# A change to a kernel

A Trainium2 kernel in raw Bass. Each change is traced through the code before it is run; then its result is given, and at the end why.

## The inputs

From the reference program:

~~~python
D_MODEL = 2048
BATCH = 1
SEQ = 256
DEPTH = 1
CHUNK = 64
Q_BLOCK = 128
MIX_WIDTH = D_MODEL
EPS = 1e-6
MLA_HEADS = 8
MLA_Q_LORA = 512
MLA_KV_LORA = 256
MLA_NOPE = 128
MLA_ROPE = 64
MLA_V = 128
ROPE_BASE = 10000.0
SB_HEADS = 8
SB_DIM = 64
FOX_HEADS = 8
FOX_DIM = 64
IN_SIZES = (MLA_Q_LORA, MLA_KV_LORA, MLA_ROPE, 3 * SB_HEADS * SB_DIM, 3 * FOX_HEADS * FOX_DIM, FOX_HEADS)
IN_WIDTH = MLA_Q_LORA + MLA_KV_LORA + MLA_ROPE + 3 * SB_HEADS * SB_DIM + 3 * FOX_HEADS * FOX_DIM + FOX_HEADS
OUT_SIZES = (MLA_HEADS * MLA_V, SB_HEADS * SB_DIM, FOX_HEADS * FOX_DIM)
D_FF = 4 * D_MODEL
kernel_name = 'hybrid_mla_stickbreak_fox_block'
_drawn_inputs = setup_inputs
def setup_inputs(seed: int = 0) -> dict:
    key = jax.random.key(seed)
    ks = jax.random.split(key, 20)
    n = jax.random.normal
    f32 = jnp.float32
    L, D = DEPTH, D_MODEL
    return {
        'x': n(ks[0], (BATCH, SEQ, D), f32),
        'c': n(ks[1], (BATCH, D), f32),
        'w_ada': n(ks[2], (L, D, 6 * D), f32) * (0.5 * D ** -0.5),
        'b_ada': n(ks[3], (L, 6 * D), f32) * 0.01,
        'norm_mix': 1.0 + 0.02 * n(ks[4], (L, D), f32),
        'w_in': n(ks[5], (L, D, IN_WIDTH), f32) * D ** -0.5,
        'q_norm': 1.0 + 0.02 * n(ks[6], (L, MLA_Q_LORA), f32),
        'w_uq': n(ks[7], (L, MLA_Q_LORA, MLA_HEADS * (MLA_NOPE + MLA_ROPE)), f32) * MLA_Q_LORA ** -0.5,
        'kv_norm': 1.0 + 0.02 * n(ks[8], (L, MLA_KV_LORA), f32),
        'w_ukv': n(ks[9], (L, MLA_KV_LORA, MLA_HEADS * (MLA_NOPE + MLA_V)), f32) * MLA_KV_LORA ** -0.5,
        'b_forget': 0.1 * n(ks[10], (L, FOX_HEADS), f32),
        'out_norm': 1.0 + 0.02 * n(ks[11], (L, MIX_WIDTH), f32),
        'w_out': n(ks[12], (L, MIX_WIDTH, D), f32) * MIX_WIDTH ** -0.5,
        'norm_ffn': 1.0 + 0.02 * n(ks[13], (L, D), f32),
        'w_ff1': n(ks[14], (L, D, D_FF), f32) * D ** -0.5,
        'w_ff2': n(ks[15], (L, D_FF, D), f32) * D_FF ** -0.5,
        'final_norm': 1.0 + 0.02 * n(ks[16], (D,), f32),
    }
def setup_inputs(seed=0):
    import zlib
    import numpy as np
    out = dict(_drawn_inputs(seed))
    spreads = {}
    factors = {'b_ada': 2.997,
     'norm_mix': 8.0,
     'q_norm': 8.0,
     'kv_norm': 8.0,
     'b_forget': 8.0,
     'out_norm': 21.845,
     'norm_ffn': 16.76,
     'final_norm': 24.563}
    for name, (base, spread) in spreads.items():
        noise = np.random.default_rng([zlib.crc32(name.encode()), seed]).standard_normal(out[name].shape)
        drawn = base * np.exp(spread * noise) if base else spread * noise
        out[name] = __import__('jax').numpy.asarray(drawn.astype(out[name].dtype))
    for name, factor in factors.items():
        out[name] = (out[name] * factor).astype(out[name].dtype)
    return out
~~~

## The kernel

This version passes the check below. Parts that the changes do not touch are left out, as marked.

~~~python
from contextlib import ExitStack
import numpy as np
import concourse.bass as bass
from concourse import mybir
P = 128
D, S, FF = 2048, 256, 8192
EPS = 1e-6
KT = D // P
H, QL, KVL, NOPE, ROPE, VD = 8, 512, 256, 128, 64, 128
DH = 64
CHUNK, ROPE_BASE = 64, 10000.0
MASKED = -1e30
BW = 512
UK = 2
UC = UK * BW
RING = 4
LAG = RING
AHEAD = LAG + RING
U_IN = 8 * (KT // UK)
U_UQ, U_UKV = 3 * (QL // P // UK), 4 * (KVL // P // UK)
U_LAT = U_UQ + U_UKV
LAT_ENDS = [1, 3, 5, 6, 7, 8, 9]
U_OUT = (D // BW) * (KT // UK)
HALF = FF // 2 // P
U_FF1 = (FF // 2 // BW) * (KT // UK)
U_FF2 = (D // BW) * (HALF // UK)
B_LAT = U_IN
B_OUT = B_LAT + U_LAT
B_FF = B_OUT + U_OUT
UNITS = B_FF + 2 * (U_FF1 + U_FF2)
ADA = 4
SH_A, SC_A, G_A, SH_M, SC_M, G_M = range(6)
QT = KT // 4
QC = KT
A_GA, A_SHM, A_SCM, A_GM, A_END = 64, 96, 128, 160, 192
def ada_of(a):
    pair, side, half = a // 4, a % 2, a % 4 // 2
    if a < A_GA:
        return (SC_A, SH_A)[side], pair, half
    return (G_A, SH_M, SC_M, G_M)[a // 32 - 2], pair % 8 * 2 + side, half
USE_XS = 0
USE_IN = 1
USE_LSTAT = 33
USE_LAT = 34
USE_ROT, USE_VM, USE_VS = 41, 42, 43
USE_OT = 44
USE_OUT = 46
USE_FFN = 50
USE_FF1A, USE_FF2A, USE_FF1B, USE_FF2B, USE_END = 51, 59, 63, 71, 75
READY = {use: n + 1 for n, use in enumerate((
    USE_XS, USE_LSTAT, USE_ROT, USE_VM, USE_VS, USE_OT, USE_OT + 1, USE_FFN, USE_END))}
R_MIX, R_CQ, R_CKV, R_O, R_FFN = 0, 8, 10, 11, 19
C_C, C_B, C_MIX, C_FFN, C_OUT, C_FIN, C_QN, C_KVN, C_BF, C_ONE = np.cumsum(
    [0, D // P, 6 * KT, KT, KT, KT, KT, QL // P, KVL // P, 1]).tolist()
C_END = C_ONE + P
K_ID, K_ROT, K_COS, K_SIN, K_FOX, K_SB, K_MLA, K_SEG, K_SEL = np.cumsum(
    [0, P, P, S, S, 3 * P, 3 * P, 3 * P, 3 * P]).tolist()
K_END = K_SEL + H
F32, F32R = mybir.dt.float32, mybir.dt.float32r
ALU, ACT, AX = mybir.AluOpType, mybir.ActivationFunctionType, mybir.AxisListType
SB, ML, FX, HEADS = 0, 1, 2, 3 * H
def kind(i):
    return i % 3
def place(i):
    return (0, 2, 1)[kind(i)] * H + i // 3
def width(i):
    return VD if kind(i) == ML else DH
def softmaxes(i):
    return i - (i + 2) // 3
SCORE, MASK, SOFT, STICK, WEIGH, TURN, COPY, MIX, READ, SUM = range(10)
STEPS = HEADS + SUM
ZM = WEIGH - MASK + 1
T_CQ, T_CKV, T_KR, T_F, T_SB, T_FX = 0, 4, 6, 7, 8, 20
def hybrid_block(nc, xt_in, cols_in, consts_in, w_ada, weights, c_row, out):
    ctx = ExitStack()
    with ctx:
        def sb(name, shape, dt=F32, at=ctx):
            return at.enter_context(nc.sbuf_tensor(name, shape, dt))
        def sem(name):
            return ctx.enter_context(nc.semaphore(name))
        raw = sb("raw", [P, RING, UK, BW])
        w_hi = sb("w_hi", [P, RING, UK, BW], F32R)
        w_lo = sb("w_lo", [P, RING, UK, BW], F32R)
        xT = sb("xT", [P, KT, S])
        ada = sb("ada", [P, ADA, D // 2])
        c_rep = sb("c_rep", [P, D])
        tmp = sb("tmp", [P, 4, S])
# ... lines 88 to 111 left out
        with ExitStack() as r:
            pT = sb("pT", [P, 32, S], F32, r)
            consts = sb("consts", [P, K_END], F32, r)
            v_mla = sb("v_mla", [P, 2, H * VD], F32, r)
            o_tok1 = sb("o_tok1", [P, D], F32, r)
            with ExitStack() as v:
                lat = sb("lat", [P, 6, 2, S], F32R, v)
            zm = sb("zm", [P, ZM, 3 * P], F32, r)
            el = sb("el", [P, 2, 3 * P], F32, r)
            stick = sb("stick", [P, 2, 3 * P], F32, r)
        act = sb("act", [P, HALF, 2, S], F32R)
        ssq = sb("ssq", [P, 4, S])
        sq = sb("sq", [P, 4, S])
        v_sb = pT[:, T_CQ:T_CQ + 4, :].rearrange("p a b -> p (a b)").rearrange("p (t n) -> p t n", t=2)
        v_fx = pT[:, T_SB + 8:T_SB + 12, :].rearrange("p a b -> p (a b)").rearrange("p (t n) -> p t n", t=2)
        o_tok = [o_tok0, o_tok1]
        rope_raw = tmp
        ones = cols[:, C_ONE:C_ONE + P]
        ident = consts[:, K_ID:K_ID + P]
        def scratch(t):
            return t[:, :, :].rearrange("p a b -> p (a b)")
        probs = [scratch(tmp)[:, i * 384:i * 384 + 384] for i in range(2)]
        probsT = [scratch(tmp2)[:, i * 384:i * 384 + 384] for i in range(2)]
        osq = [scratch(t)[:, 768:1024] for t in (tmp, tmp2)]
        ps = [ctx.enter_context(nc.psum_tensor(f"ps{i}", [P, 4, 512], F32)) for i in range(2)]
        ld_cols, ld_x, ld_const, ld_out = sem("ld_cols"), sem("ld_x"), sem("ld_const"), sem("ld_out")
        raw_full = [sem(f"raw_full{i}") for i in range(RING)]
        ada_full = [sem(f"ada_full{i}") for i in range(ADA)]
        hi_done = sem("hi_done")
        lo_done = sem("lo_done")
        unit_used = sem("unit_used")
        psum_ready = sem("psum_ready")
        psum_free = sem("psum_free")
        ada_done = sem("ada_done")
        silu_step = sem("silu_step")
        c_saved, c_spread = sem("c_saved"), sem("c_spread")
        one_added = sem("one_added")
        gain_ready = sem("gain_ready")
        zeroed = sem("zeroed")
        x_new = sem("x_new")
        sq_done = sem("sq_done")
        ssq_done = sem("ssq_done")
        mean_done, root_done, rstd_ready = sem("mean_done"), sem("root_done"), sem("rstd_ready")
        t_ready = sem("t_ready")
        op_hi, op_lo = sem("op_hi"), sem("op_lo")
        relu_done, relu2, squared = sem("relu_done"), sem("relu2"), sem("squared")
        act_hi, act_lo = sem("act_hi"), sem("act_lo")
        cq_summed = sem("cq_summed")
        part_done = sem("part_done")
        rope_term, rope_done = sem("rope_term"), sem("rope_done")
        v_copied = sem("v_copied")
        forget_step = sem("forget_step")
        neg_f_ready = sem("neg_f_ready")
        fox_filled = sem("fox_filled")
        fox_b_ready = sem("fox_b_ready")
        q_scaled = sem("q_scaled")
        scores_done = sem("scores_done")
        masked = sem("masked")
        max_done = sem("max_done")
        abs_done, exp_done, ln_done = sem("abs_done"), sem("exp_done"), sem("ln_done")
        softplus_done, stick_done, log_p_done = sem("softplus_done"), sem("stick_done"), sem("log_p_done")
        probs_ready, probs_turned, probs_copied = sem("probs_ready"), sem("probs_turned"), sem("probs_copied")
        out_ready = sem("out_ready")
        inverse_done = sem("inverse_done")
        out_read, out_squared, out_summed = sem("out_read"), sem("out_squared"), sem("out_summed")
        normed_vec, normed_pool = sem("normed_vec"), sem("normed_pool")
        result_ready = sem("result_ready")
        block = ctx.enter_context(nc.Block())
        def set_of(use):
            return ps[use % 2][:, 0:2, :].rearrange("p b (h t) -> p (b h) t", h=2)
        def scaled(n):
            return n - 8 if n >= R_FFN else n
        def head_col(i):
            return VD * (i // 3) if kind(i) == ML else H * VD + DH * place(i)
        @block.sync
        def _(sp):
            def load_unit(u):
                slot = u % RING
                if u >= RING:
                    sp.wait_ge(lo_done, u - RING + 1)
                sp.dma_start(raw[:, slot, :, :].rearrange("p k n -> p (k n)"),
                             weights[u, :, :]).then_inc(raw_full[slot], 16)
            def load_ada(a):
                slot = a % ADA
                if a >= ADA:
                    sp.wait_ge(ada_done, a - ADA + 1)
                sp.dma_start(ada[:, slot, :], w_ada[a, :, :]).then_inc(ada_full[slot], 16)
            sp.dma_start(cols[:, :], cols_in).then_inc(ld_cols, 16)
            load_ada(0)
            sp.dma_start(xT[:, :, :].rearrange("p k t -> p (k t)"), xt_in).then_inc(ld_x, 16)
            load_ada(1)
            load_ada(2)
            for a in range(3, ADA):
                load_ada(a)
            for u in range(RING):
                load_unit(u)
            for a in range(8):
                load_ada(a + ADA)
            load_unit(RING)
            load_unit(RING + 1)
            for a in range(8, 12):
                load_ada(a + ADA)
            load_unit(RING + 2)
            load_unit(RING + 3)
            for a in range(12, 16):
                load_ada(a + ADA)
            for q in range(4):
                if q == 3:
                    sp.dma_start(consts[:, :], consts_in).then_inc(ld_const, 16)
                for b in range(8):
                    load_unit(QC * q + AHEAD + 2 * b)
                    load_unit(QC * q + AHEAD + 2 * b + 1)
                    for a in range(2):
                        load_ada(16 * (q + 1) + 2 * b + a + ADA)
            loaded = AHEAD
            for n in range(7):
                for u in range(loaded, LAT_ENDS[n] + 1 + AHEAD):
                    load_unit(B_LAT + u)
                loaded = LAT_ENDS[n] + 1 + AHEAD
                for a in range(2):
                    load_ada(A_GA + 16 + 2 * n + a + ADA)
            for a in range(A_GA + 30, A_SCM):
                load_ada(a + ADA)
            for j in range(U_OUT):
                load_unit(B_OUT + AHEAD + j)
                load_ada(A_SCM + j + ADA)
            for j in range(UNITS - B_FF - AHEAD):
                load_unit(B_FF + AHEAD + j)
                if j % 2 == 1 and A_GM + j // 2 + ADA < A_END:
                    load_ada(A_GM + j // 2 + ADA)
            for j in range(4):
                sp.wait_ge(result_ready, 4 * j + 4)
                src = (tmp, tmp2, sq, ssq)[j]
                sp.dma_start(out[:, 4 * j * S:(4 * j + 4) * S], scratch(src)).then_inc(ld_out, 16)
            sp.wait_ge(ld_out, 64)
        @block.scalar
        def _(sc):
            def hi(u0, step, it, j):
                slot = (u0 + j) % RING
                sc.wait_ge(raw_full[slot], 16 * ((u0 + j) // RING + 1) + (16 * step // RING) * it)
                if u0 + j >= RING:
                    sc.wait_ge(unit_used, u0 + j - RING + 1 + step * it)
                sc.activation(w_hi[:, slot, :, :], raw[:, slot, :, :], ACT.Copy).then_inc(hi_done, 1)
            def square(blocks, it, blk, added):
                sc.wait_ge(x_new, 4 * blocks + 8 * it)
                sc.wait_ge(ssq_done, added)
                sc.activation(sq[:, :, :], xT[:, blk:blk + 4, :], ACT.Square).then_inc(sq_done, 1)
            def square_tiles(blocks, added):
                sc.wait_ge(ssq_done, added)
                for n in range(4):
                    sc.wait_ge(x_new, 4 * blocks - 3 + n)
                    sc.activation(sq[:, n, :], xT[:, KT - 4 + n, :], ACT.Square).then_inc(sq_done, 1)
            def root(n, halves=1):
                sc.wait_ge(mean_done, n)
                sc.activation(rstd[:, 0:halves, :], rstd[:, 0:halves, :], ACT.Sqrt).then_inc(root_done, 1)
            def operand_hi(n, dst, bias):
                sc.wait_ge(t_ready, scaled(n) + 1)
                t = tmp[:, 2 * (n % 2):2 * (n % 2) + 2, :]
                if bias is None:
                    sc.activation(dst[:, :, 0, :], t, ACT.Copy).then_inc(op_hi, 1)
                else:
                    sc.activation(dst[:, 0, 0, :], t[:, 0, :], ACT.Identity, bias=bias[:, 0:1])
                    sc.activation(dst[:, 1, 0, :], t[:, 1, :], ACT.Identity, bias=bias[:, 1:2]).then_inc(op_hi, 1)
            sc.wait_ge(ld_cols, 16)
            sc.activation(c_act[:, :], cols[:, C_C:C_C + KT], ACT.Exp, scale=-1.0).then_inc(silu_step, 1)
            sc.wait_ge(silu_step, 4)
            sc.dma_start(c_row.rearrange("(p j) -> p j", p=P), c_act[:, :]).then_inc(c_saved, 16)
            sc.wait_ge(c_saved, 16)
            sc.dma_start(c_rep[:, :], c_row.unsqueeze(0).to_broadcast([P, D])).then_inc(c_spread, 16)
            sc.wait_ge(ld_x, 16)
            for b in range(4):
                if b:
                    sc.wait_ge(ssq_done, b)
                sc.activation(sq[:, :, :], xT[:, 4 * b:4 * b + 4, :], ACT.Square).then_inc(sq_done, 1)
            for j in range(RING):
                hi(0, 0, 0, j)
            root(1)
            def mix_hi(j):
                sc.wait_ge(ada_done, 8 * j + 8)
                operand_hi(R_MIX + j, hT[:, 2 * j:2 * j + 2, :, :], mod[:, SH_A, 2 * j:2 * j + 2])
            mix_hi(0)
            mix_hi(1)
            for q in range(4):
                for b in range(8):
                    hi(QC * q + LAG, 0, 0, 2 * b)
                    hi(QC * q + LAG, 0, 0, 2 * b + 1)
                    if q < 3 and b == 4:
                        mix_hi(2 * q + 2)
                if q < 3:
                    mix_hi(2 * q + 3)
            sc.wait_ge(part_done, 32)
            for i, n in ((0, 4), (1, 2)):
                if i:
                    sc.wait_ge(cq_summed, 1)
                sc.activation(tmp2[:, 0:n, :], pT[:, T_CQ + 4 * i:T_CQ + 4 * i + n, :],
                              ACT.Square).then_inc(sq_done, 1)
            root(2, halves=2)
            for n in range(3):
                operand_hi(R_CQ + n, lat[:, 2 * n:2 * n + 2, :, :], None)
            fx = foxB[0:H, 0, :]
            fl = foxB[0:H, 1, :]
            sc.wait_ge(forget_step, 1)
            sc.activation(fl, fx, ACT.Abs).then_inc(forget_step, 1)
            sc.wait_ge(forget_step, 2)
            sc.activation(fl, fl, ACT.Exp, scale=-1.0).then_inc(forget_step, 1)
            sc.wait_ge(forget_step, 3)
            sc.activation(fl, fl, ACT.Ln, bias=cols[0:H, C_ONE:C_ONE + 1]).then_inc(forget_step, 1)
            sc.wait_ge(forget_step, 6)
            sc.activation(foxG[32:32 + H, :], foxA[0:H, :], ACT.Copy, scale=-1.0).then_inc(neg_f_ready, 1)
            for n, e in enumerate(LAT_ENDS):
                for u in range(LAG if n == 0 else LAT_ENDS[n - 1] + 1 + LAG, e + 1 + LAG):
                    hi(B_LAT, 0, 0, u)
            sc.wait_ge(psum_ready, READY[USE_VM])
            sc.activation(v_mla[:, 0, :], ps[USE_VM % 2][:, 0:2, :].rearrange("p a b -> p (a b)"),
# ... lines 326 to 328 left out
            def soft_parts(i):
                n = i // 3
                e = el[:, n % 2, :]
                sc.wait_ge(masked, i + 1)
                if n >= 2:
                    sc.wait_ge(stick_done, n - 1)
                sc.activation(e, zm[:, i % ZM, :], ACT.Abs).then_inc(abs_done, 1)
                sc.wait_ge(abs_done, n + 1)
                sc.activation(e, e, ACT.Exp, scale=-1.0).then_inc(exp_done, 1)
                sc.wait_ge(exp_done, n + 1)
                sc.activation(e, e, ACT.Ln, bias=cols[:, C_ONE:C_ONE + 1]).then_inc(ln_done, 1)
            def weights_of(i):
                p = probs[i % 2]
                if i >= 2:
                    sc.wait_ge(probs_turned, i - 1)
                if kind(i) == SB:
                    sc.wait_ge(log_p_done, i // 3 + 1)
                    sc.activation(p, zm[:, i % ZM, :], ACT.Exp).then_inc(probs_ready, 1)
                else:
                    sc.wait_ge(max_done, 2 * softmaxes(i) + 2)
                    sc.activation(p[:, 0:P], zm[:, i % ZM, 0:P], ACT.Exp, bias=mx[:, place(i), 0:1],
                                  accum_out=row[:, place(i), 0:1])
                    sc.activation(p[:, P:3 * P], zm[:, i % ZM, P:3 * P], ACT.Exp, bias=mx[:, place(i), 1:2],
                                  accum_out=row[:, place(i), 1:2]).then_inc(probs_ready, 1)
            def copy_pt(i):
                sc.wait_ge(probs_turned, i + 1)
                if i >= 2:
                    sc.wait_ge(out_ready, i - 1)
                sc.activation(probsT[i % 2], ps[0][:, 2 + i % 2, 0:3 * P], ACT.Copy).then_inc(probs_copied, 1)
            for t in range(STEPS):
                if 0 <= t - SOFT < HEADS and kind(t - SOFT) == SB:
                    soft_parts(t - SOFT)
                if 0 <= t - WEIGH < HEADS:
                    weights_of(t - WEIGH)
                if 0 <= t - COPY < HEADS:
                    copy_pt(t - COPY)
            sc.wait_ge(mean_done, 3)
            sc.activation(hss[:, :, :], hss[:, :, :], ACT.Sqrt).then_inc(root_done, 1)
            for j in range(8):
                use = USE_OT + j // 4
                if j % 4 == 0:
                    sc.wait_ge(psum_ready, READY[use])
                for k in range(2):
                    c = C_OUT + 2 * j + k
                    ins = sc.activation(hT[:, 2 * j + k, 0, :], ps[use % 2][:, j % 4, k * S:(k + 1) * S],
                                        ACT.Copy, scale=cols[:, c:c + 1])
                ins.then_inc(op_hi, 1)
            for b in range(4):
                for j in range(8):
                    hi(B_OUT + LAG, 0, 0, 8 * b + j)
                if b < 3:
                    square(b + 1, 0, 4 * b, 4 + b)
            square_tiles(4, 7)
            root(4)
            for j in range(8):
                if j == 0:
                    sc.wait_ge(ada_done, A_SCM)
                operand_hi(R_FFN + j, hT[:, 2 * j:2 * j + 2, :, :], mod[:, SH_M, 2 * j:2 * j + 2])
            for half in range(2):
                base = B_FF + half * (U_FF1 + U_FF2)
                use1 = (USE_FF1A, USE_FF1B)[half]
                for it in range(4):
                    for b in range(2):
                        for j in range(8):
                            hi(base + LAG, 16, it, 8 * b + j)
                        sc.wait_ge(unit_used, base + 8 * b + 8 + 16 * it)
                        sc.wait_ge(squared, 8 * half + b + 2 * it)
                        sc.activation(tmp[:, :, :], set_of(use1 + b + 2 * it), ACT.Relu).then_inc(relu_done, 1)
                        sc.wait_ge(relu2, 8 * half + b + 1 + 2 * it)
                        sc.activation(act[:, 4 * b + 8 * it:4 * b + 8 * it + 4, 0, :], tmp2[:, :, :],
                                      ACT.Copy).then_inc(act_hi, 1)
                def down(it, last=False):
                    for b in range(2):
                        for j in range(16):
                            if not (last and b == 1 and j >= 16 - LAG):
                                hi(base + U_FF1 + LAG, 32, it, 16 * b + j)
                        if last and b == 1:
                            square_tiles(12, 10)
                        elif half == 1:
                            square(8 + b + 1, it, 4 * b + 8 * it, 7 + b + 2 * it)
                if half == 0:
                    for it in range(2):
                        down(it)
                else:
                    down(0)
                    down(1, last=True)
            root(5)
        @block.gpsimd
        def _(gp):
            def add_squares(n):
                gp.wait_ge(sq_done, n)
                gp.tensor_tensor(ssq[:, :, :], ssq[:, :, :], sq[:, :, :], ALU.add).then_inc(ssq_done, 1)
            gp.memset(ssq[:, :, :], 0.0).then_inc(zeroed, 1)
            gp.wait_ge(zeroed, 1)
            for b in range(4):
                add_squares(b + 1)
            gp.wait_ge(part_done, 32)
            gp.memset(foxA[:, :], 0.0).then_inc(fox_filled, 1)
            gp.memset(foxG[:, :], 0.0).then_inc(fox_filled, 1)
            gp.wait_ge(fox_filled, 2)
            gp.memset(foxA[32:32 + H, :], 1.0).then_inc(fox_filled, 1)
            gp.wait_ge(fox_filled, 3)
            gp.memset(foxG[0:H, :], 1.0).then_inc(fox_filled, 1)
            gp.wait_ge(fox_filled, 4)
            def stick_weight(i):
                gp.wait_ge(stick_done, i // 3 + 1)
                z = zm[:, i % ZM, :]
                gp.tensor_tensor(z, z, stick[:, i // 3 % 2, :], ALU.subtract).then_inc(log_p_done, 1)
            def fox_operand(i):
                n = i // 3
                if n >= 2:
                    gp.wait_ge(scores_done, i - 5)
                gp.tensor_scalar(foxB[:, n % 2, :], foxG[:, :], consts[:, K_SEL + n:K_SEL + n + 1], None,
                                 ALU.mult).then_inc(fox_b_ready, 1)
            def out_square(i):
                d = width(i)
                gp.wait_ge(out_read, i + 1)
                if i >= 2:
                    gp.wait_ge(out_summed, i - 1)
                for q in range(2):
                    o = o_tok[q][:, head_col(i):head_col(i) + d]
                    ins = gp.tensor_tensor(osq[i % 2][:, q * d:q * d + d], o, o, ALU.mult)
                ins.then_inc(out_squared, 1)
            gp.wait_ge(neg_f_ready, 1)
            for t in range(STEPS):
                if t + 2 < HEADS and kind(t + 2) == FX:
                    fox_operand(t + 2)
                if 0 <= t - STICK < HEADS and kind(t - STICK) == SB:
                    stick_weight(t - STICK)
                if 0 <= t - READ < HEADS:
                    out_square(t - READ)
            gp.wait_ge(inverse_done, 2 * H + 1)
            o = o_tok[1][:, H * VD:].rearrange("p (h d) -> p h d", d=DH)
            gp.tensor_tensor(o, o, hss[:, 0:2 * H, 1].unsqueeze(2).to_broadcast([P, 2 * H, DH]),
                             ALU.mult).then_inc(normed_pool, 1)
            gp.memset(ssq[:, :, :], 0.0).then_inc(zeroed, 1)
            gp.wait_ge(zeroed, 2)
            for b in range(3):
                add_squares(6 + b + 1)
            gp.wait_ge(psum_ready, READY[USE_FFN])
            gp.memset(ssq[:, :, :], 0.0).then_inc(zeroed, 1)
            gp.wait_ge(zeroed, 3)
            for b in range(3):
                add_squares(13 + b + 1)
        @block.vector
        def _(ve):
            def lo(u):
                slot = u % RING
                ve.wait_ge(hi_done, u + 1)
                ve.tensor_tensor(w_lo[:, slot, :, :], raw[:, slot, :, :],
                                 w_hi[:, slot, :, :].bitcast(F32), ALU.subtract).then_inc(lo_done, 1)
            def ada_tile(a):
                slot = a % ADA
                g, kt, half = ada_of(a)
                first = half_sum[:, a % 2:a % 2 + 1] if half else (plus_one[:, kt:kt + 1] if g == SC_A else plus_one[:, KT + kt:KT + kt + 1] if g == SC_M
                         else cols[:, C_B + KT * g + kt:C_B + KT * g + kt + 1])
                ve.wait_ge(ada_full[slot], 16 * (a // ADA + 1))
                if a >= 2:
                    ve.wait_ge(ada_done, a - 1)
                ve.tensor_tensor_reduce(out=ada[:, slot, :], in0=ada[:, slot, :], scale=1.0, scalar=first,
                                        in1=c_rep[:, half * D // 2:(half + 1) * D // 2], op0=ALU.mult, op1=ALU.add,
                                        accum_out=mod[:, g, kt:kt + 1] if half else half_sum[:, a % 2:a % 2 + 1]
                                        ).then_inc(ada_done, 1)
            def mean(use, bank, half, width):
                return ve.tensor_scalar(rstd[:, half, :], ps[use % 2][:, bank, 0:S], 1.0 / width, EPS,
                                        ALU.mult, ALU.add)
            def invert(n, done, halves=1):
                ve.wait_ge(root_done, n)
                ve.reciprocal(rstd[:, 0:halves, :], rstd[:, 0:halves, :]).then_inc(rstd_ready, 1)
                ve.wait_ge(rstd_ready, done)
            def make_gain(g, c, k0, n, last):
                ve.wait_ge(ada_done, last + 1)
                ve.tensor_tensor(gain[:, k0:k0 + n], mod[:, g, k0:k0 + n], cols[:, c + k0:c + k0 + n],
                                 ALU.mult).then_inc(gain_ready, 1)
            def slot_of(n):
                return tmp[:, 2 * (n % 2):2 * (n % 2) + 2, :]
            def scaled_pair(n, src, g, half):
                if n >= 2:
                    ve.wait_ge(op_lo, n - 1)
                for k in range(2):
                    ins = ve.scalar_tensor_tensor(out=slot_of(n)[:, k, :], in0=src[:, k, :], scalar=g[:, k:k + 1],
                                                  in1=rstd[:, half, :], op0=ALU.mult, op1=ALU.mult)
                ins.then_inc(t_ready, 1)
            def operand_lo(n, dst, bias):
                ve.wait_ge(op_hi, n + 1)
                if bias is None:
                    ve.tensor_tensor(dst[:, :, 1, :], slot_of(n), dst[:, :, 0, :].bitcast(F32),
                                     ALU.subtract).then_inc(op_lo, 1)
                else:
                    for k in range(2):
                        ins = ve.scalar_tensor_tensor(out=dst[:, k, 1, :], in0=slot_of(n)[:, k, :],
                                                      scalar=bias[:, k:k + 1], in1=dst[:, k, 0, :].bitcast(F32),
                                                      op0=ALU.add, op1=ALU.subtract)
                    ins.then_inc(op_lo, 1)
            def norm_t(r0, j):
                scaled_pair(r0 + j, xT[:, 2 * j:2 * j + 2, :], gain[:, 2 * j:2 * j + 2], 0)
            def norm_lo(r0, shift, j):
                operand_lo(r0 + j, hT[:, 2 * j:2 * j + 2, :, :], mod[:, shift, 2 * j:2 * j + 2])
            def read_block(dst, use, used, add=False):
                ve.wait_ge(unit_used, used)
                if add:
                    return ve.tensor_tensor(dst, dst, set_of(use), ALU.add)
                return ve.tensor_copy(dst, set_of(use))
            def gate_block(use, used, step, blocks, blk, g, it):
                ve.wait_ge(unit_used, used + step * it)
                for n in range(4):
                    x = xT[:, blk + n, :]
                    ins = ve.scalar_tensor_tensor(out=x, in0=set_of(use)[:, n, :], scalar=mod[:, g, blk + n:blk + n + 1],
                                                  in1=x, op0=ALU.mult, op1=ALU.add).then_inc(x_new, 1)
                ve.wait_ge(x_new, 4 * blocks + 4 + 8 * it)
                ve.sem_inc(psum_free, 1)
            ve.sem_inc(psum_free, 1)
            ve.wait_ge(ld_cols, 16)
            for n, g in enumerate((SC_A, SC_M)):
                ve.tensor_scalar(plus_one[:, n * KT:(n + 1) * KT], cols[:, C_B + KT * g:C_B + KT * g + KT], 1.0, None,
                                 ALU.add).then_inc(one_added, 1)
            ve.wait_ge(silu_step, 1)
            den = small[:, 0:KT]
            ve.tensor_scalar(den, c_act[:, :], 1.0, None, ALU.add).then_inc(silu_step, 1)
            ve.wait_ge(silu_step, 2)
            ve.reciprocal(den, den).then_inc(silu_step, 1)
            ve.wait_ge(silu_step, 3)
# ... lines 551 to 553 left out
            def mix_gain(j):
                make_gain(SC_A, C_MIX, 2 * j, 2, 8 * j + 7)
                ve.wait_ge(gain_ready, j + 1)
# ... lines 557 to 579 left out
            for q in range(4):
                for b in range(8):
                    u = QC * q + 2 * b
                    lo(u + LAG)
                    lo(u + LAG + 1)
                    ada_tile(16 * (q + 1) + 2 * b)
                    ada_tile(16 * (q + 1) + 2 * b + 1)
                    if q < 3 and b == 4:
                        mix_gain(2 * q + 2)
                        norm_t(R_MIX, 2 * q + 2)
                    if q < 3 and b == 5:
                        norm_lo(R_MIX, SH_A, 2 * q + 2)
                    if q < 3 and b == 7:
                        mix_gain(2 * q + 3)
                        norm_t(R_MIX, 2 * q + 3)
# ... lines 595 to 598 left out
                    ve.sem_inc(psum_free, 1)
                    if q < 3 and b == 7:
                        norm_lo(R_MIX, SH_A, 2 * q + 3)
            ve.wait_ge(psum_ready, READY[USE_LSTAT])
# ... lines 603 to 623 left out
            ve.wait_ge(fox_filled, 2)
            ve.tensor_tensor_scan(foxA[0:H, :], consts[0:H, K_SEG:K_SEG + 1].to_broadcast([H, S]), fx, 0.0,
                                  ALU.mult, ALU.add).then_inc(forget_step, 1)
            dests = [q_nope[:, 0:4, :], q_nope[:, 4:8, :], rope_raw[:, :, :], k_nope[:, 0:4, :],
                     k_nope[:, 4:8, :], vT[:, 0:4, :], vT[:, 4:8, :]]
            for n, e in enumerate(LAT_ENDS):
                for u in range(LAG if n == 0 else LAT_ENDS[n - 1] + 1 + LAG, e + 1 + LAG):
                    lo(B_LAT + u)
                ada_tile(A_GA + 16 + 2 * n)
                ada_tile(A_GA + 16 + 2 * n + 1)
                read_block(dests[n], USE_LAT + n, B_LAT + e + 1).then_inc(psum_free, 1)
            ada_tile(A_GA + 30)
            ada_tile(A_GA + 31)
            ve.wait_ge(psum_free, USE_LAT + 8)
            cos, sin = consts[:, K_COS:K_COS + S], consts[:, K_SIN:K_SIN + S]
            cos4 = cos.unsqueeze(1).to_broadcast([P, 4, S])
            sin4 = sin.unsqueeze(1).to_broadcast([P, 4, S])
# ... lines 641 to 656 left out
            def masked_scores(i):
# ... lines 658 to 662 left out
                if kind(i) == ML:
                    ve.scalar_tensor_tensor(out=z, in0=s, scalar=(NOPE + ROPE) ** -0.5,
                                            in1=consts[:, K_MLA:K_MLA + 3 * P], op0=ALU.mult,
                                            op1=ALU.add).then_inc(masked, 1)
                else:
                    k = K_SB if kind(i) == SB else K_FOX
                    ve.tensor_tensor(z, s, consts[:, k:k + 3 * P], ALU.add).then_inc(masked, 1)
                if kind(i) != SB:
                    ve.wait_ge(masked, i + 1)
                    ve.tensor_reduce(mx[:, place(i), 0:1], z[:, 0:P], AX.X, ALU.max, negate=True).then_inc(max_done, 1)
                    ve.tensor_reduce(mx[:, place(i), 1:2], z[:, P:3 * P], AX.X, ALU.max, negate=True).then_inc(max_done, 1)
            def stick_sums(i):
                n = i // 3
                e, z, r = el[:, n % 2, :], zm[:, i % ZM, :], stick[:, n % 2, :]
                ve.wait_ge(ln_done, n + 1)
                ve.scalar_tensor_tensor(out=e, in0=z, scalar=0.0, in1=e, op0=ALU.max,
                                        op1=ALU.add).then_inc(softplus_done, 1)
                ve.wait_ge(softplus_done, n + 1)
                if n >= 2:
                    ve.wait_ge(log_p_done, n - 1)
                ve.tensor_tensor_scan(r[:, ::-1], consts[:, K_SEG:K_SEG + 3 * P][:, ::-1], e[:, ::-1], 0.0,
                                      ALU.mult, ALU.add).then_inc(stick_done, 1)
            def read_output(i):
# ... lines 686 to 697 left out
            def sum_squares(i):
                d = width(i)
                ve.wait_ge(out_squared, i + 1)
                ve.tensor_reduce(hss[:, place(i), :], osq[i % 2][:, 0:2 * d].rearrange("p (q d) -> p q d", q=2),
                                 AX.X, ALU.add).then_inc(out_summed, 1)
            for t in range(STEPS + 1):
                if 0 <= t - MASK < HEADS:
                    masked_scores(t - MASK)
                if 0 <= t - STICK < HEADS and kind(t - STICK) == SB:
                    stick_sums(t - STICK)
                if 0 <= t - READ < HEADS:
# ... lines 709 to 739 left out
            for b in range(4):
                for j in range(8 * b, 8 * b + 8):
                    lo(B_OUT + LAG + j)
                    ada_tile(A_SCM + j)
                gate_block(USE_OUT + b, B_OUT + 8 * b + 8, 0, b, 4 * b, G_A, 0)
            make_gain(SC_M, C_FFN, 0, KT, A_GM - 1)
            ve.wait_ge(gain_ready, 9)
            ve.wait_ge(psum_ready, READY[USE_FFN])
# ... lines 748 to 756 left out
            for half in range(2):
                base = B_FF + half * (U_FF1 + U_FF2)
                use1 = (USE_FF1A, USE_FF1B)[half]
                for it in range(8):
                    for j in range(8):
                        lo(base + LAG + 8 * it + j)
                        if half == 0 and j % 2 == 1:
                            ada_tile(A_GM + 4 * it + j // 2)
                    n = 8 * half + it + 1
                    ve.wait_ge(relu_done, n)
# ... lines 767 to 777 left out
                if half == 0:
                    ve.wait_ge(ada_done, A_END)
                def down(it, last=False):
                    for b in range(2):
                        for j in range(16):
                            if not (last and b == 1 and j >= 16 - LAG):
                                lo(base + U_FF1 + LAG + 32 * it + 16 * b + j)
                        gate_block(use2 + b + 2 * it, base + U_FF1 + 16 * b + 16, 32, 4 + 4 * half + b,
                                   4 * b + 8 * it, G_M, it)
# ... lines 787 to 800 left out
        def _(pe):
            def take(use):
                if use >= 1:
                    pe.wait_ge(psum_free, use)
            def unit(u, acc, rhs, kt0, ready, first, last):
                slot = u % RING
                pe.wait_ge(*ready)
                pe.wait_ge(hi_done, u + 1)
                for k in range(UK):
                    for n in range(4):
                        w = w_hi[:, slot, k, n * P:(n + 1) * P]
                        for half in range(2):
                            pe.matmul(acc[:, n, :], w, rhs[:, kt0 + k, half, :],
                                      start=first and k == 0 and n % 2 == 0 and half == 0, stop=False,
                                      skip_group_check=True)
                pe.wait_ge(lo_done, u + 1)
                for k in range(UK):
                    for n in range(4):
                        ins = pe.matmul(acc[:, n, :], w_lo[:, slot, k, n * P:(n + 1) * P], rhs[:, kt0 + k, 0, :],
                                        start=False, stop=last and k == UK - 1, skip_group_check=True)
                ins.then_inc(unit_used, 1)
            def product(u0, units, use, rhs, kt0, ready):
                take(use)
                for j in range(units):
                    unit(u0 + j, set_of(use), rhs, kt0 + UK * j, ready(j), j == 0, j == units - 1)
            def token_sums(use, bank, src, n):
                for k in range(n):
                    ins = pe.matmul(ps[use % 2][:, bank, 0:S], ones, src[:, k, :], start=(k == 0), stop=(k == n - 1))
                return ins
            def residual_sums(use, bank, added, squares):
                s = ps[use % 2][:, bank, 0:S]
                pe.wait_ge(ssq_done, added)
                for k in range(4):
                    pe.matmul(s, ones, ssq[:, k, :], start=(k == 0), stop=False)
                for k in range(4):
                    pe.wait_ge(sq_done, squares + k + 1)
                    ins = pe.matmul(s, ones, sq[:, k, :], start=False, stop=(k == 3))
                ins.then_inc(psum_ready, 1)
# ... lines 839 to 841 left out
            for q in range(4):
                for b in range(8):
                    product(QC * q + 2 * b, 2, USE_IN + 8 * q + b, hT, QT * q, lambda j: (op_lo, R_MIX + 2 * q + j + 1))
            take(USE_LSTAT)
            pe.wait_ge(sq_done, 5)
# ... lines 847 to 849 left out
            for n in range(3):
                product(B_LAT + 2 * n, 2, USE_LAT + n, lat, 0, lambda j: (op_lo, R_CQ + j + 1))
            for n in range(4):
                product(B_LAT + U_UQ + n, 1, USE_LAT + 3 + n, lat, 4, lambda j: (op_lo, R_CKV + 1))
            pe.wait_ge(ld_const, 16)
            take(USE_ROT)
            rotate = consts[:, K_ROT:K_ROT + P]
            for b in range(2):
                pe.matmul(ps[USE_ROT % 2][:, b, :], rotate, rope_raw[:, 2 * b:2 * b + 2, :], start=True, stop=True)
# ... lines 859 to 894 left out
            def transpose_p(i):
                pe.wait_ge(probs_ready, i + 1)
                if i >= 2:
                    pe.wait_ge(probs_copied, i - 1)
                for b in range(3):
                    ins = pe.transpose(ps[0][:, 2 + i % 2, b * P:(b + 1) * P], probs[i % 2][:, b * P:(b + 1) * P],
                                       ident)
                ins.then_inc(probs_turned, 1)
            def weigh_v(i):
                d, n = width(i), i // 3
                v = (v_sb, v_mla, v_fx)[kind(i)][:, :, n * d:(n + 1) * d]
                pe.wait_ge(probs_copied, i + 1)
                if i >= 2:
                    pe.wait_ge(out_read, i - 1)
                o, pt = ps[1][:, i % 2, :], probsT[i % 2]
                pe.matmul(o[:, 0:d], pt[:, 0:P], v[:, 0, :], start=True, stop=True)
                pe.matmul(o[:, d:2 * d], pt[:, P:2 * P], v[:, 0, :], start=True, stop=False)
                pe.matmul(o[:, d:2 * d], pt[:, 2 * P:3 * P], v[:, 1, :], start=False, stop=True).then_inc(out_ready, 1)
# ... lines 913 to 934 left out
            for b in range(4):
                product(B_OUT + 8 * b, 8, USE_OUT + b, hT, 0, lambda j: (op_lo, R_O + j + 1))
            take(USE_FFN)
            residual_sums(USE_FFN, 1, 7, 9)
            for half in range(2):
                base = B_FF + half * (U_FF1 + U_FF2)
                use1, use2 = ((USE_FF1A, USE_FF2A), (USE_FF1B, USE_FF2B))[half]
                for b in range(8):
# ... lines 943 to 947 left out
def feature_columns(v):
    return np.asarray(v).reshape(-1, P).T
# ... lines 950 to 970 left out
def units_of(w):
    k, n = w.shape
    return w.reshape(k // (UK * P), UK, P, n // BW, BW).transpose(3, 0, 2, 1, 4).reshape(-1, P, UC)
def kernel(x, c, w_ada, b_ada, norm_mix, w_in, q_norm, w_uq, kv_norm, w_ukv, b_forget,
# ... lines 975 to 992 left out
    weights = np.concatenate([units_of(w) for w in parts])
    ada = a(w_ada)[0].T.reshape(6, KT, P, D)
    ada = np.stack([ada[g, kt, :, half * (D // 2):(half + 1) * (D // 2)] for g, kt, half in map(ada_of, range(A_END))])
    cols = np.zeros((P, C_END), f32)
    for at, v in ((C_B, a(b_ada)[0]), (C_MIX, a(norm_mix)[0]), (C_FFN, a(norm_ffn)[0]),
# ... lines 998 to 1003 left out
    xt = a(x)[0].reshape(S, KT, P).transpose(2, 1, 0).reshape(P, -1)
    arrays = {"xt": xt, "cols": cols, "consts": shape_constants(), "ada": ada, "weights": weights}
    arrays = {n: np.ascontiguousarray(v) for n, v in arrays.items()}
    nc = bacc.Bacc("TRN2", target_bir_lowering=False, num_devices=1)
    aps = [nc.dram_tensor(f"in_{n}", v.shape, F32, kind="ExternalInput").ap() for n, v in arrays.items()]
    y = nc.dram_tensor("y", (P, KT * S), F32, kind="ExternalOutput").ap()
    c_row = nc.dram_tensor("c_row", (D,), F32, kind="Internal").ap()
# ... lines 1011 to 1015 left out
~~~

## The check

Each version is built for the chip and then run in the instruction-level simulator with its race detector on. The run must end, and the outputs must be finite and agree with the reference within bounds. A version can fail by a data race, a semaphore race, a deadlock, NaN or inf, wrong values, a read of memory that it has not written, or a refusal by the build. The simulator fills memory that was never written with NaN and refuses most reads of bytes that still belong to an earlier tile. The race detector takes semaphore waits and drains, with what follows from them, as order. Queue order serves between TensorE's matmuls and transposes, except in the row-tile case below; on another engine it does not order a compute instruction's write after an earlier compute instruction's read, whatever the distance. It also counts as data races, when nothing orders them, two engines on one PSUM bank and 32-partition quadrant, reads included; two matmuls from different row tiles of one tiling mode into one bank and quadrant; and two Pool instructions in which different Q7 cores both read or both write the same 16 partitions, the cores being counted from each operand's start partition. A wait on an engine's compute instruction covers its earlier compute instructions. Most reads of SBUF or PSUM bytes last written under another tensor's name are refused, padding included.

## Change 1, to the kernel above

~~~diff
--- before.py
+++ after.py
@@ -191,54 +191,13 @@
                     sp.wait_ge(lo_done, u - RING + 1)
                 sp.dma_start(raw[:, slot, :, :].rearrange("p k n -> p (k n)"),
                              weights[u, :, :]).then_inc(raw_full[slot], 16)
-            def load_ada(a):
-                slot = a % ADA
-                if a >= ADA:
-                    sp.wait_ge(ada_done, a - ADA + 1)
-                sp.dma_start(ada[:, slot, :], w_ada[a, :, :]).then_inc(ada_full[slot], 16)
             sp.dma_start(cols[:, :], cols_in).then_inc(ld_cols, 16)
-            load_ada(0)
             sp.dma_start(xT[:, :, :].rearrange("p k t -> p (k t)"), xt_in).then_inc(ld_x, 16)
-            load_ada(1)
-            load_ada(2)
-            for a in range(3, ADA):
-                load_ada(a)
-            for u in range(RING):
+            for u in range(B_LAT - 32 + AHEAD):
                 load_unit(u)
-            for a in range(8):
-                load_ada(a + ADA)
-            load_unit(RING)
-            load_unit(RING + 1)
-            for a in range(8, 12):
-                load_ada(a + ADA)
-            load_unit(RING + 2)
-            load_unit(RING + 3)
-            for a in range(12, 16):
-                load_ada(a + ADA)
-            for q in range(4):
-                if q == 3:
-                    sp.dma_start(consts[:, :], consts_in).then_inc(ld_const, 16)
-                for b in range(8):
-                    load_unit(QC * q + AHEAD + 2 * b)
-                    load_unit(QC * q + AHEAD + 2 * b + 1)
-                    for a in range(2):
-                        load_ada(16 * (q + 1) + 2 * b + a + ADA)
-            loaded = AHEAD
-            for n in range(7):
-                for u in range(loaded, LAT_ENDS[n] + 1 + AHEAD):
-                    load_unit(B_LAT + u)
-                loaded = LAT_ENDS[n] + 1 + AHEAD
-                for a in range(2):
-                    load_ada(A_GA + 16 + 2 * n + a + ADA)
-            for a in range(A_GA + 30, A_SCM):
-                load_ada(a + ADA)
-            for j in range(U_OUT):
-                load_unit(B_OUT + AHEAD + j)
-                load_ada(A_SCM + j + ADA)
-            for j in range(UNITS - B_FF - AHEAD):
-                load_unit(B_FF + AHEAD + j)
-                if j % 2 == 1 and A_GM + j // 2 + ADA < A_END:
-                    load_ada(A_GM + j // 2 + ADA)
+            sp.dma_start(consts[:, :], consts_in).then_inc(ld_const, 16)
+            for u in range(B_LAT - 32 + AHEAD, UNITS):
+                load_unit(u)
             for j in range(4):
                 sp.wait_ge(result_ready, 4 * j + 4)
                 src = (tmp, tmp2, sq, ssq)[j]
@@ -415,6 +374,13 @@
             root(5)
         @block.gpsimd
         def _(gp):
+            def load_ada(a):
+                slot = a % ADA
+                if a >= ADA:
+                    gp.wait_ge(ada_done, a - ADA + 1)
+                gp.dma_start(ada[:, slot, :], w_ada[a, :, :]).then_inc(ada_full[slot], 16)
+            for a in range(4):
+                load_ada(a)
             def add_squares(n):
                 gp.wait_ge(sq_done, n)
                 gp.tensor_tensor(ssq[:, :, :], ssq[:, :, :], sq[:, :, :], ALU.add).then_inc(ssq_done, 1)
@@ -422,6 +388,8 @@
             gp.wait_ge(zeroed, 1)
             for b in range(4):
                 add_squares(b + 1)
+            for a in range(4, 76):
+                load_ada(a)
             gp.wait_ge(part_done, 32)
             gp.memset(foxA[:, :], 0.0).then_inc(fox_filled, 1)
             gp.memset(foxG[:, :], 0.0).then_inc(fox_filled, 1)
@@ -450,7 +418,11 @@
                     ins = gp.tensor_tensor(osq[i % 2][:, q * d:q * d + d], o, o, ALU.mult)
                 ins.then_inc(out_squared, 1)
             gp.wait_ge(neg_f_ready, 1)
+            for a in range(76, 100):
+                load_ada(a)
             for t in range(STEPS):
+                if t >= 2 and 100 + t - 2 < 130:
+                    load_ada(100 + t - 2)
                 if t + 2 < HEADS and kind(t + 2) == FX:
                     fox_operand(t + 2)
                 if 0 <= t - STICK < HEADS and kind(t - STICK) == SB:
@@ -463,10 +435,17 @@
                              ALU.mult).then_inc(normed_pool, 1)
             gp.memset(ssq[:, :, :], 0.0).then_inc(zeroed, 1)
             gp.wait_ge(zeroed, 2)
-            for b in range(3):
-                add_squares(6 + b + 1)
+            for b in range(4):
+                for a in range(130 + 8 * b, 138 + 8 * b):
+                    load_ada(a)
+                if b < 3:
+                    add_squares(6 + b + 1)
+            load_ada(162)
+            load_ada(163)
             gp.wait_ge(psum_ready, READY[USE_FFN])
             gp.memset(ssq[:, :, :], 0.0).then_inc(zeroed, 1)
+            for a in range(164, A_END):
+                load_ada(a)
             gp.wait_ge(zeroed, 3)
             for b in range(3):
                 add_squares(13 + b + 1)
~~~

### Trace

Step 1, the hunks in order.
(a) `block.sync`: `load_ada` and all its calls leave. The unit loads become `range(B_LAT - 32 + AHEAD)`, then `consts`, then the rest up to `UNITS`. Touched: `raw`, `consts`, `raw_full`, `ld_const`, and the wait on `lo_done`.
(b) `block.gpsimd` head: `load_ada` is defined on `gp`, with tiles 0..3 loaded at once. Touched: `ada` slots 0..3, `ada_full`, `ada_done`.
(c) After the first four `add_squares`: tiles 4..75.
(d) After `neg_f_ready`: tiles 76..99, then one tile per trip of the heads loop for t from 2, tiles 100..129.
(e) After the second memset of `ssq`: tiles 130..161 in four groups of eight, with `add_squares(7..9)` between, then 162 and 163.
(f) After `READY[USE_FFN]`: tiles 164..191, between the memset and its wait.

Step 2, hunk (a), coverage and slots. B_LAT = U_IN = 8 * (16 // 2) = 64 and AHEAD = 8, so the first loop runs u = 0..39 and the second u = 40..UNITS-1. Every unit is loaded once, in order. Unit 0 is slot 0 with no wait; unit 4 is slot 0 after `lo_done` 1; unit 39 is slot 3 after `lo_done` 36. `lo(u)` follows `hi_done` u+1, so both readers of `raw` have finished. Closed by `sp.wait_ge(lo_done, u - RING + 1)`.

Step 3, does the earlier `consts` load hit live bytes? It used to go after units 0..55 and now goes after 0..39. In region `r`, per partition, `pT` takes 32 KiB and `consts` the next 2312 * 4 = 9248 bytes. `act`, `ssq` and `sq` start at the region's base after `r` closes: `act` covers 0..64 KiB, `ssq` 64..68, `sq` 68..72. So the early `ssq` and `sq` do not meet `consts`; only `act` does, and it is written in the feed-forward part. PE's readers still stand behind `ld_const` (`pe.wait_ge(ld_const, 16)`). Nothing wrong here in the printed lines.

Step 4, hunk (b): is a Pool DMA legal, and does the slot reuse hold? The Trainium skill lets GpSimd issue plain DMAs, with descriptors generated in software, and the full increment of 16 means all data has landed. Tile a waits for `ada_done` a-3, that is, completion of tile a-4, the previous user of slot a % 4. Example: a = 4 waits for 1; a = 75 waits for 72. `ada_tile` reads and overwrites `ada[:, slot, :]` in one instruction that increments `ada_done`, so the new write follows it. The order of data accesses is sound.

Step 5, hunk (c), first trips: can Pool reach tile 4? It must pass `add_squares(1..4)`, which wait for `sq_done` 1..4. Scalar gives these after `ld_cols`, `silu_step` 4, `c_saved`, `c_spread` and `ld_x`. Vector supplies its own `silu_step` increments before its tiles (some lines there are left out). Tiles 0..3 are already in flight. Scalar's `sc.wait_ge(ssq_done, b)` is fed by the same Pool loop. No cycle at this place.

Step 6, hunk (c), last trip: what does Vector need before Pool moves on? Pool loads 4..75 and then meets `gp.wait_ge(part_done, 32)`. In the quarter loop Vector issues `ada_tile(16 * (q + 1) + 2 * b)` and its successor in each trip. At q = 0, b = 0 these are tiles 16 and 17. At q = 3, b = 0 they are 64 and 65; at b = 5, 74 and 75; at b = 6, 76 and 77; at b = 7, 78 and 79. So tiles 76..79 belong to the quarter loop itself.

Step 7, who raises `part_done`? The increment is not in a printed line; lines 595 to 598, at the end of that loop's trip, are left out. The printed code of scalar, gpsimd and sync holds no increment of it. The loop makes 4 * 8 = 32 trips, one per `product(QC * q + 2 * b, 2, USE_IN + 8 * q + b, ...)`, and Scalar and Pool wait for exactly 32. Scalar waits for 32 before it squares the latent parts of `pT`. The count therefore stands for the 32 blocks, the last belonging to trip q = 3, b = 7, whose product must accumulate before it is read.

Step 8, following that to its end. At q = 3, b = 6, `ada_tile(76)` has slot 0 and waits `ada_full[0]` >= 16 * (76 // 4 + 1) = 320. Slot 0 has received tiles 0, 4, ..., 72, which are 19 loads, so 304. The 20th load is `load_ada(76)`, which now stands in `for a in range(76, 100)`, behind both `part_done` 32 and `neg_f_ready` 1 on Pool's queue. Vector stops with at most 30 trips finished, so `part_done` stays at about 30. Pool cannot pass 32, and never issues tile 76. Could another queue load it? Hunk (a) removed every `load_ada` from sync, so no.

Step 9, does the rest change that? `neg_f_ready` comes from Scalar after `forget_step` 6, itself after Vector's post-loop scan, so the second wait is also behind Vector's stop. In the old code sync loaded tiles up to 83 within the quarter loop without any wait on `part_done`; that freedom is what was lost. PE waits for `lo_done` or `psum_free` from the stopped Vector, and Scalar for `unit_used`.

Step 10, remaining places, briefly. In (d), t = 2..31 gives tiles 100..129; STEPS = 24 + 9 = 33, so the trips exist. In (e), 130 + 32 = 162, and 162, 163 follow; in (f), 164..191. Coverage of 0..191 is complete and each tile appears once. Whether tiles 100..129 would serve Vector in time depends on lines 709 to 739 in part, and is never reached. `ada_full[slot]` is raised by one engine's loads serialised through `ada_done`, so no semaphore race shows before the stop.

Step 11, weighing. Slot reuse and the `consts` move hold up. The circular wait is on every schedule: Vector's tile 76 needs a load that Pool keeps behind `part_done` 32, which needs Vector's trips after tile 76. The one uncertainty is the unseen increment line, and the count of 32 blocks fixes its meaning. The forecast is a hang in the last quarter of the input product.

Verdict before the run: it deadlocks (chance of passing: 4 in 100).

### Result

The version deadlocked.

~~~text
DeadlockException: Deadlock detected!
simulate(): machine quiescent with 21 timeline(s) still parked — deadlock:
  core 0 I-1035: parked on SemWait { wait: SyncWait { sync_type: semaphore, id: 139, ant_name: Some("part_done"), wait_mode: sem_ge_imm, wait_value: Some(32), wait_reg: None }, receive_overhead_ns: 8 }
  core 0 I-192: parked on SemWait { wait: SyncWait { sync_type: semaphore, id: 113, ant_name: Some("lo_done"), wait_mode: sem_ge_imm, wait_value: Some(67), wait_reg: None }, receive_overhead_ns: 0 }
  core 0 I-2476: parked on SemWait { wait: SyncWait { sync_type: semaphore, id: 139, ant_name: Some("part_done"), wait_mode: sem_ge_imm, wait_value: Some(32), wait_reg: None }, receive_overhead_ns: 35 }
[cut]
~~~

## Trying a fix

Step 8 found this. `part_done` 32 is the parked Pool wait ahead of `load_ada(76)`, and Scalar's before its squares; `lo_done` 67 is sync's wait for unit 70, since Vector, held at `ada_tile(76)`, finished only units 0 to 65. The message is cut after three of 21.

~~~diff
--- before.py
+++ after.py
@@ -389,5 +389,5 @@
             for b in range(4):
                 add_squares(b + 1)
-            for a in range(4, 76):
+            for a in range(4, 84):
                 load_ada(a)
             gp.wait_ge(part_done, 32)
@@ -419,5 +419,5 @@
                 ins.then_inc(out_squared, 1)
             gp.wait_ge(neg_f_ready, 1)
-            for a in range(76, 100):
+            for a in range(84, 100):
                 load_ada(a)
             for t in range(STEPS):
~~~

Tiles 76 to 83 now precede `part_done`; the last waits for `ada_done` 80, which Vector reaches in trip 31 without Pool's later work. Tiles 84 to 99 stay behind `neg_f_ready`, and 99 needs only tile 95, before the heads. Every tile is still loaded once. The main risk is the heads loop, whose `ada_tile` calls are left out: a Pool trip might wait for a tile Vector makes too late. The output and feed-forward groups count out. Chance of passing: 85 in 100.

The patched version passed the check.

The run confirms that tiles 0 to 191 can all be loaded from Pool's queue in this order; it was not run on a chip. The patch cures the cycle and keeps all `ada` loads on Pool. The forecast's risk in the heads loop rested on left-out `ada_tile` calls and did not come about. No run tested the moved `consts` load alone.

## Why change 1 failed

The rule that decides the case comes from the code: a queue issues in order, so a DMA behind an unmet wait is never issued. In the kernel above, sync loaded tiles 76 to 83 inside the quarter loop, with no wait on `part_done` in front of them. The cycle consists of semaphore waits in the program, so a chip would hang as well (not run).

The trace in hindsight. Step 8 decided it, with the slot count of tile 76.

Step 9 is false in "Scalar for `unit_used`". Vector finished b = 5, so, if use 0 was freed on a left-out line, `psum_free` is 32 and `product` for use 32 runs. `unit_used` then reaches 64, which is all that the last `hi` of that loop, unit 67, needs, and Scalar goes on to its wait on `part_done`.

Step 5 is false in listing `c_spread` among what Scalar's squares come after: Scalar issues that DMA but does not wait for it. The step's conclusion, no cycle there, stands.

Steps 7 and 8 rested on the left-out `part_done` increment; the message confirms that the count was not reached. The pass of the patched version settles in the simulator step 10's doubt about tiles 100 to 129, and step 3's early `consts` load, since it keeps those lines.

To carry over. When loads move to a queue that carries other waits, find for each such wait the last load issued before it, and check that the work raising that semaphore needs no later load.
